# A change to a kernel

A Trainium2 kernel in raw Bass. Each change is traced through the code before it is run; then its result is given, and at the end why.

## The inputs

From the reference program:

~~~python
D_MODEL = 2048
BATCH = 1
SEQ = 256
DEPTH = 2
PLE_DIM = 256
N_EVEN = (DEPTH + 1) // 2
N_ODD = DEPTH // 2
CHUNK = 64
CONV_W = 4
EPS = 1e-6
A_DK = 128
A_WIDTH = D_MODEL // 2
A_HEADS = A_WIDTH // A_DK
A_DV = A_WIDTH // A_HEADS
A_QK = A_HEADS * A_DK
B_WIDTH = D_MODEL // 2
B_BLOCK = 128
B_BLOCKS = B_WIDTH // B_BLOCK
LRU_C = 8.0
C_DK = 128
C_DV = 256
C_WIDTH = D_MODEL
C_HEADS = C_WIDTH // C_DV
C_QK = C_HEADS * C_DK
EVEN_IN = 2 * A_QK + 2 * A_WIDTH + 2 * B_WIDTH
EVEN_MIX = A_WIDTH + B_WIDTH
ODD_IN = 2 * C_QK + 3 * C_WIDTH + 2 * C_HEADS
ODD_MIX = C_WIDTH
N_EVEN_2 = (DEPTH + 1) // 2
N_ODD_2 = DEPTH // 2
N_MEM = 256
ROPE_THETA = 500000.0
ROT_FRAC = 4
Q_BLOCK = 128
MLA_HEADS = 8
MLA_Q_RANK = 512
MLA_KV_RANK = 256
MLA_NOPE = 128
MLA_ROPE = 64
MLA_V = 128
MOBA_HEADS = 8
MOBA_DH = 128
MOBA_BLOCK = 256
MOBA_TOPK = 3
MOBA_QCHUNK = 32
SWA_HEADS = 16
SWA_KV_HEADS = 2
SWA_DH = 64
SWA_WINDOW = 128
DIL_HEADS = 6
DIL_DH = 128
MEM_HEADS = 4
MEM_DH = 128
def setup_inputs(seed=0):
    out = dict(first_inputs(seed))
    for name, value in second_inputs(seed + 1).items():
        if name != "x":
            out[name + "_2"] = value
    return out
def setup_inputs(seed=0):
    import zlib
    import numpy as np
    out = dict(_drawn_inputs(seed))
    spreads = {}
    factors = {'e_norm': 4.604,
     'a_lb_logits': 8.0,
     'a_norm': 7.356,
     'b_conv_b': 3.951,
     'b_b_r': 8.0,
     'b_b_i': 8.0,
     'o_norm': 5.548,
     'c_conv_b': 8.0,
     'c_b_i': 8.0,
     'c_norm': 8.0,
     'ple_norm': 4.487,
     'ev_norm_g_2': 8.0,
     'ev_q_norm_g_2': 8.0,
     'ev_kv_norm_g_2': 8.0,
     'ev_mem_norm_g_2': 8.0,
     'od_norm_g_2': 8.0,
     'od_sinks_2': 48.776,
     'od_mem_norm_g_2': 8.0,
     'final_norm_g_2': 7.852}
    for name, (base, spread) in spreads.items():
        noise = np.random.default_rng([zlib.crc32(name.encode()), seed]).standard_normal(out[name].shape)
        drawn = base * np.exp(spread * noise) if base else spread * noise
        out[name] = __import__('jax').numpy.asarray(drawn.astype(out[name].dtype))
    for name, factor in factors.items():
        out[name] = (out[name] * factor).astype(out[name].dtype)
    return out
~~~

## The kernel

This version passes the check below. Parts that the changes do not touch are left out, as marked.

~~~python
# ... lines 1 to 3 stand in the diff
D = 2048
KD = D // P
EPS = 1e-6
SLOTS = 4
RAW_SLOTS = 8
CELLS_MAX = 4
PACKED = P // 2
NEG = -1.0e30
def stage_table():
# ... lines 13 to 67 left out
def halves_in_turn(st, p, q, units):
    cells = range(len(st.units[q]))
    if len(units) < 4:
        turns = [cells[k:k + st.nb] for k in range(0, len(cells), st.nb)]
        return [(c, half) for turn in turns for half in (HIGH, LOW) for c in turn]
    chunk = units[0] > 0 or len(units) < st.upp or st.name in ("evgate_a", "evgate_b")
# ... lines 74 to 79 stand in the diff
        self.width = row[5] if len(row) > 5 else 0
        self.narrow = self.name in ("ple0", "ple1", "uq", "ukv")
        self.units = [[(k, 0)] for k in range(self.blocks)] if self.width else unit_cells(self.blocks, self.nb)
# ... lines 83 to 128 left out
def build(nc, A, out):
# ... lines 130 to 134 left out
    AX = mybir.AxisListType.X
    ADD, SUB, MUL, MAX = ALU.add, ALU.subtract, ALU.mult, ALU.max
    ds = bass.ds
    ST = stages()
    ctx = ExitStack()
    with ctx:
        def sb(name, shape, dt=F32):
            return ctx.enter_context(nc.sbuf_tensor(name, shape, dt))
        def sem(name):
            return ctx.enter_context(nc.semaphore(name))
# ... lines 145 to 161 left out
        tb = sb("tb", [P, 2, T])
        sq = sb("sq", [P, 2, 2, T])
        sq_sum, sq_own = sq[:, 0, :, :], sq[:, 1, :, :]
        rs = sb("rs", [P, 5, T])
        RS_LAYER, RS_PLE, RS_Q, RS_MEM, RS_FIRST = range(5)
        RS_KV = RS_PLE
        rst = sb("rst", [P, 12])
        RST_X, RST_H1, RST_X2, RST_MEM, RST_KV, RST_X3 = range(0, 12, 2)
# ... lines 170 to 173 left out
        ident = sb("ident", [P, P])
# ... lines 175 to 180 left out
        ps = ctx.enter_context(nc.psum_tensor("ps", [P, 8, 512], F32))
        X = {"xa": xa, "xb": xb, "xs": xs}
# ... lines 183 to 186 left out
        ml_squares, ml_root, ml_y = small[:, 44:46], small[:, 46:48], w[:, 42:44, :]
# ... lines 188 to 222 left out
        gain_loaded, ident_loaded = sem("gain_loaded"), sem("ident_loaded")
        cols_loaded, consts_loaded = sem("cols_loaded"), sem("consts_loaded")
        unit_loaded = [sem(f"unit_loaded{i}") for i in range(RAW_SLOTS)]
        act_rounded, unit_used = sem("act_rounded"), sem("unit_used")
        lo_pool, lo_dve = sem("lo_pool"), sem("lo_dve")
        pair_out = sem("pair_out")
        x_ready = sem("x_ready")
# ... lines 230 to 236 stand in the diff
        out_stored = sem("out_stored")
        out_act, out_dve = sem("out_act"), sem("out_dve")
# ... lines 239 to 256 left out
        cv_pre, cv_sig, cv_done = sem("cv_pre"), sem("cv_sig"), sem("cv_done")
        mg_split = sem("mg_split")
        mg_in, mg_exp, mg_lf, mg_g, mg_gcols, mg_max = (
            sem("mg_in"), sem("mg_exp"), sem("mg_lf"), sem("mg_g"), sem("mg_gcols"), sem("mg_max"))
        ml_s, ml_mask, ml_e, ml_p, ml_o, ml_h, ml_var, ml_std = (
            sem("ml_s"), sem("ml_mask"), sem("ml_e"), sem("ml_p"), sem("ml_o"), sem("ml_h"),
            sem("ml_var"), sem("ml_std"))
        ml_sq, ml_turned, ml_hi = sem("ml_sq"), sem("ml_turned"), sem("ml_hi")
# ... lines 265 to 276 left out
        for name, squares, additions in (("x", 8, 7), ("ple0", 8, 7), ("h1", 8, 7), ("mem", 8, 7), ("ple1", 8, 7),
                                         ("first", 16, 14), ("cq", 2, 1), ("ckv", 1, 0), ("x3", 8, 7)):
# ... lines 279 to 281 left out
        STORED = {name: st.pair0 for name, st in ST.items()}
        GATED = {"evgate_a": ("y2", 0), "evgate_b": ("y2", 4), "odgate": ("y3", 0)}
        ZX_AT, ZX_END, n = {}, {}, 0
        for slot in range(18):
            units = [4, 4, 4, 4, 4, 3, 3, 3, 3][slot % 9]
# ... lines 287 to 299 left out
        class Steps:
            def __init__(self, eng, s):
                self.eng, self.s, self.n = eng, s, 0
            def post(self, ins):
                self.n = self.n + 1
                ins.then_inc(self.s, 1)
# ... lines 306 to 311 left out
        def pairs_loop(eng, count, body, first=0, steps=None, per=0, turn=2):
# ... lines 313 to 326 left out
        def banks(st, par, nb=None):
            at = 6 if st.name == "evkpe" else 2 * ((st.pair0 + par) % 2)
            return slice(at, at + (nb or st.nb))
        def one_bank(st, p):
# ... lines 331 to 336 stand in the diff
        LO_COUNT, n, m = [], 0, 0
        for st_ in ST.values():
# ... lines 339 to 352 left out
        def wait_lo(eng, st, p, q, back=0):
# ... lines 354 to 363 left out
            count = LO_COUNT[st.unit0 + last * st.upp + q]
            eng.wait_ge(lo_dve if mine else lo_pool, (p + before) * each + (count - last * each))
        block = ctx.enter_context(nc.Block())
        @block.sync
        def _(sp):
            def load(st):
                wd = A["w_" + st.name]
                def pair(p, par, units=None):
                    for q in units or range(st.upp):
                        at = sum(st.sizes[:q])
                        slot, _, n, unit, _ = unit_of(st, p, par, q)
# ... lines 375 to 392 left out
            def constants_behind(p):
                if p == 1:
                    sp.dma_start(ident[:], A["ident"]).then_inc(ident_loaded, 16)
# ... lines 396 to 413 left out
        def _(pool):
            def split(st):
                def pair(p, par, units=None):
                    for q in units or range(st.upp):
                        if (not isinstance(p, int) or p >= st.lo_from) and q in st.lo_dve:
                            continue
                        at, slot, n, unit, _ = unit_of(st, p, par, q)
# ... lines 421 to 458 left out
        def _(pe):
            mm = nc.tensor.matmul
            def product(st, p, par, new=None, units=None):
                x, x0 = X[st.x], 4 if st.name in ("ukv", "ukvv") else 0
                pair = st.pair0 + p
# ... lines 464 to 470 stand in the diff
                    behind_key = st.name == "evmem" and isinstance(p, int) and p == 1
# ... lines 472 to 476 left out
                bank = banks(st, par).start
# ... lines 478 to 517 left out
            def products(name, first=0, count=None, new=None, behind=None, peel=1):
                st = ST[name]
                count = st.pairs if count is None else count
# ... lines 521 to 528 left out
            def sums(name):
# ... lines 530 to 533 left out
                mm(ps[:, 7, half * T:half * T + T], ones[:, :], acc[:, 0, :], start=True, stop=True).then_inc(sums_ready, 1)
            pe.wait_ge(ones_set, 1)
            for _ in range(WARM_UP):
                mm(ps[:, 7, 0:P], ones[:, :], ones[:, :], start=True, stop=True)
            for k, (p, q) in enumerate(FRONT):
                if k == 15:
# ... lines 540 to 553 stand in the diff
                    pe.wait_ge(lr_conv, 1)
# ... lines 555 to 558 left out
                for j in range(2):
                    wt = (gs, pt)[j][:, :, :, :].rearrange("p a b c -> p (a b c)")
# ... lines 561 to 572 stand in the diff
                        lru_gates(LR_GATES[(p, q)])
# ... lines 574 to 583 left out
            for g in range(2):
                for level in range(9):
# ... lines 586 to 596 left out
                    for hd in range(4):
                        if level < 8:
                            for tt in range(2):
                                c, size, half = hd * T + tt * P, 2 ** level, P // 2
                                bank, at = 4 + c // 512, c % 512
# ... lines 602 to 629 left out
                pe.wait_ge(pair_out, STORED["einv"] + 2)
                a = level_sums(g)
                for hd in range(4):
                    v = w[:, 16 + 4 * g + hd, :]
                    o = ps[:, 6 + hd // 2, (hd % 2) * T:(hd % 2 + 1) * T]
                    mm(o[:, 0:P], v[:, 0:P], a[:, hd * T:hd * T + P], start=True, stop=True)
                    mm(o[:, P:T], v[:, 0:P], a[:, 1024 + hd * P:1024 + hd * P + P], start=True, stop=False)
                    ins = mm(o[:, P:T], v[:, P:T], a[:, hd * T + P:hd * T + T], start=False, stop=True)
# ... lines 638 to 649 stand in the diff
            tail(0)
            products("oqk", 0, 1, new="h1")
# ... lines 652 to 658 stand in the diff
            gx, gb = (w[:, 33 + i, :] for i in range(2))
# ... lines 660 to 666 stand in the diff
                ins = mm(ps[:, 7, c], gb[:, st_ * P:(st_ + 1) * P], gsel[:, 1, 0:8], start=False, stop=True)
            ins.then_inc(mg_g, 1)
            product(ST["ov"], 1, 1, units=range(4, 16))
            products("ov", 2, peel=2)
            pe.wait_ge(mg_max, 1)
            for st_ in range(2):
                ins = mm(ps[:, 7, 16 + 8 * st_:24 + 8 * st_], w[:, 36, st_ * P:(st_ + 1) * P], gsel[:, 0, 0:8],
# ... lines 674 to 699 stand in the diff
                for kt in range(2):
                    mm(ps[:, 4, kt * T + kt * P:(kt + 1) * T], w[:, 8 + hd, kt * P:(kt + 1) * P], w[:, hd, kt * P:T],
                       start=True, stop=True)
# ... lines 703 to 711 stand in the diff
                for t in range(2):
                    for kt in range(t + 1):
# ... lines 714 to 738 stand in the diff
                for i, hd in enumerate(heads):
# ... lines 740 to 770 left out
            def attend(couples, gate, a, values_ready, memory_ready=None):
# ... lines 772 to 776 left out
                for c, heads in enumerate(couples):
# ... lines 778 to 780 left out
                    else:
                        p, _, last = gate_chunk(couples, c)
# ... lines 783 to 787 left out
            pe.wait_ge(pair_out, STORED["ukv"] + 4)
# ... lines 789 to 795 left out
            pe.wait_ge(pair_out, STORED["evmoba"] + 8)
            attend(MOBA_COUPLES, "evgate_b", 8, STORED["evmobav"] + 2, STORED["evmemq"] + 2)
            products("evout", new="y2")
            products("odin", 0, 1, new="x3")
            sums("x3")
# ... lines 801 to 807 stand in the diff
            products("odmem", new="mem3", peel=2)
            products("odmemv")
            pe.wait_ge(pair_out, STORED["odkey"] + 1)
            pe.wait_ge(h_turned, 4)
            attend(OD_COUPLES, "odgate", 20, STORED["odw"] + 1, STORED["odmemv"] + 1)
# ... lines 813 to 836 left out
        def _(act):
# ... lines 838 to 847 left out
            def rounded(st, p, q, par=None):
                at, slot, n, unit, loads = unit_of(st, p, par, q)
                act.wait_ge(unit_loaded[at], loads)
                if st.name == "odout" and p == st.pairs - 1:
                    af(last_high(q), raw[:, at, 0:n], ACT.Copy).then_inc(act_rounded, 1)
                    return
                if not (isinstance(p, int) and unit < SLOTS):
                    act.wait_ge(unit_used, unit - SLOTS + 1)
                if st.packed:
                    af(packed_halves(slot)[0], raw[:, at, 0:n].rearrange("p (c n) -> p c n", n=PACKED),
                       ACT.Copy).then_inc(act_rounded, 1)
                    return
                af(w_hi[:, slot, 0:n], raw[:, at, 0:n], ACT.Copy).then_inc(act_rounded, 1)
            def stage(name, first=0, count=None, peel=1, behind=None, done=0):
                st = ST[name]
                count = st.pairs if count is None else count
                def pair(p, par):
                    for q in range(st.upp):
                        if not (isinstance(p, int) and p * st.upp + q < done):
                            rounded(st, p, q, par)
                        if behind:
                            behind(p, par, q)
                for p in range(first, first + peel):
                    pair(p, p % st.turn)
                pairs_loop(act, count, pair, first + peel, turn=st.turn)
# ... lines 873 to 897 left out
            def round_h(name, update, j, par, gain):
# ... lines 899 to 908 left out
                else:
                    for b in range(2):
                        ins = af(x[:, ds(j * 2 + b, 1), 0:T], hp[:, b:b + 1, :], ACT.Copy,
                                 scale=cols[:, ds(j * 2 + (COL_AT[gain] + b), 1)])
# ... lines 913 to 915 left out
            def gain_stream(name, j, par, src, gain):
                if not (isinstance(j, int) and j < 2):
                    act.wait_ge(x_ready, j + (XR[name] - 1))
                for b in range(2):
                    ins = af(spare(5 - par)[:, b, :], src[:, b, :], ACT.Copy,
                             scale=cols[:, ds(j * 2 + (COL_AT[gain] + b), 1)])
# ... lines 922 to 924 left out
            def root(name, which):
                act.wait_ge(var_ready, ROOTS[name] + 1)
                af(rs[:, which, :], ps[:, 6, 0:T], ACT.Abs_reciprocal_sqrt).then_inc(std_ready, 1)
# ... lines 928 to 997 left out
            def hgrn_inputs(p, par, q):
# ... lines 999 to 1008 left out
                if 0 <= i < 8:
# ... lines 1010 to 1012 left out
                    af(w[:, 8 + hd, :] if hd >= 4 else gate, gate, ACT.Identity, bias=small[:, 24 + hd:25 + hd],
                       scale=small[:, 32 + hd:33 + hd]).then_inc(hg_forget, 1)
# ... lines 1015 to 1018 left out
            zx, ple0 = ST["einz"], ST["ple0"]
# ... lines 1020 to 1037 left out
            for slot in range(18):
                g, level = divmod(slot, 9)
                for k, (p, q) in enumerate(ZX_AT[slot]):
# ... lines 1041 to 1043 left out
                    if slot == 14 and k == 1:
                        act.wait_ge(pair_out, STORED["einz"] + 6)
# ... lines 1046 to 1057 left out
                if slot == 4:
                    act.wait_ge(pair_out, STORED["einz"] + 2)
                    af(ob[:, 16:20, :], w[:, 24:28, :], ACT.Sigmoid).then_inc(z_sig, 1)
                if slot == 10:
                    act.wait_ge(pair_out, STORED["einz"] + 4)
                    af(ob[:, 28:32, :], ob[:, 32:36, :], ACT.Sigmoid).then_inc(z_sig, 1)
            act.wait_ge(pair_out, STORED["einz"] + 7)
# ... lines 1065 to 1072 left out
            act.wait_ge(pair_out, STORED["einz"] + 8)
# ... lines 1074 to 1107 left out
            def keep_ple(p):
                st = ST["ple1"]
                act.wait_ge(unit_used, st.unit0 + (p + 1) * st.upp)
                act.wait_ge(pair_out, st.pair0 + p)
                act.wait_ge(ml_o, 8)
                af(pl_of(1, p), one_bank(st, p), ACT.Copy).then_inc(pair_out, 1)
            def tail(l, norm, gain):
# ... lines 1115 to 1127 left out
                def gate_norm(p, par, q):
# ... lines 1129 to 1133 left out
                    else:
                        if q == 3:
                            gate_sigmoid(sg, p - 1, 1 - par)
# ... lines 1137 to 1150 stand in the diff
                    for u in range(4, 6):
                        keep_ple(u)
                stage(so.name, behind=out_rounded, peel=8, done=8 if l == 0 else 1)
                stage(sg.name, behind=gate_norm, peel=3)
# ... lines 1155 to 1171 left out
            def conv_sigmoid(p, par):
                act.wait_ge(cv_pre, p * 2 + 2)
                if not (isinstance(p, int) and p < 2):
                    act.wait_ge(cv_done, p - 1)
                af(sm[:, par, :, :], spare(4 + par), ACT.Sigmoid).then_inc(cv_sig, 1)
            def mg_behind(p, par, q):
                if p == 0 and q == 4:
                    conv_sigmoid(7, 1)
                if p == 0 and q == 10:
                    act.wait_ge(mg_in, 1)
                    af(w[:, 37, :], w[:, 37, :], ACT.Exp, scale=-1.0).then_inc(mg_exp, 1)
                if (p, q) == (0, 12):
                    act.wait_ge(cv_done, 8)
# ... lines 1185 to 1194 left out
                if p == 1 and q == 13:
                    act.wait_ge(mg_g, 2)
                    af(small[:, 0:16], ps[:, 7, 0:16], ACT.Copy).then_inc(mg_gcols, 1)
# ... lines 1198 to 1200 left out
            ogz = ST["ogz"]
            def gate_sigmoids(p):
                act.wait_ge(unit_used, ogz.unit0 + (p + 1) * ogz.upp)
                act.wait_ge(rst_ready, 2)
                if p:
                    act.wait_ge(pair_out, STORED["ogz"] + p)
                for t in range(2):
                    ins = af(gs[:, t, :, :].rearrange("p a b -> p (a b)"), ogz_bank(p, t), ACT.Sigmoid,
                             scale=rst[:, RST_H1 + t:RST_H1 + t + 1])
                    if t == 0:
                        step.post(ins)
                ins.then_inc(y_gate, 1)
            def gates_behind(p, par, q):
                if (p, q) == (0, 2):
                    act.wait_ge(mg_m, 1)
                    af(small[:, 16:32], ps[:, 7, 16:32], ACT.Exp, scale=-2.0).then_inc(mg_e, 1)
                if (p, q) == (1, 3):
# ... lines 1218 to 1230 stand in the diff
                    ins = af(xa[:, 2 * hd + cb, 0:T], ps[:, 6, cb * T:(cb + 1) * T], ACT.Copy,
                             scale=col("c_norm", 1, 2 * hd + cb))
                    if cb == 0:
                        step.post(ins)
                ins.then_inc(ml_hi, 1)
            act.wait_ge(cv_done, 8)
# ... lines 1237 to 1258 stand in the diff
                stream("mem2", j, j)
            def memory_stream(j):
# ... lines 1261 to 1277 left out
            def rank_gain(name, j, bank, after):
                act.wait_ge(x_ready, after)
                act.wait_ge(pair_out, STORED["evc"] + j + 1)
# ... lines 1281 to 1332 left out
            def attend(couples, gate, a, then):
# ... lines 1334 to 1346 left out
                for c, heads in enumerate(couples):
                    p, _, last = gate_chunk(couples, c)
# ... lines 1349 to 1436 left out
        def _(dve):
# ... lines 1438 to 1468 left out
            def take(st, p, par, dst, scale):
                tt(dst, sums_of(st, p, par), along(rs[:, scale, :], st.nb), MUL).then_inc(pair_out, 1)
            def store(name, buf, at, scale, first=0, count=None, adding=None, behind=0):
                st = ST[name]
                def pair(p, par):
                    dst = buf[:, ds(p * st.nb + at, st.nb), :]
                    lower(st, p, par)
                    take(st, p, par, dst, scale)
                    if adding:
                        add_squares(adding, p - behind)
                count = st.pairs if count is None else count
                peel = max(first, min(count, st.lo_from)) if st.lo_dve else first
                for p in range(first, peel):
                    pair(p, p % st.turn)
                pairs_loop(dve, count, pair, peel, steps=step, per=2, turn=st.turn)
                dve.wait_ge(pair_out, STORED[name] + count)
# ... lines 1485 to 1490 left out
            def add_squares(name, j):
                at, added, _, _ = NORMS[name]
# ... lines 1493 to 1502 left out
            def lower_x(src, x, kt, count, gain=None):
# ... lines 1504 to 1515 left out
                dve.wait_ge(x_ready, count)
# ... lines 1517 to 1521 left out
            def newton(r, v, t, tell=False):
                step(tt(t, v, r, MUL))
                step(stt(t, t, -0.5, r, MUL, MUL))
                if tell:
                    told[0] += 1
                    stt(r, t, 1.5, r, ADD, MUL).then_inc(rs_ready, 1)
                    dve.wait_ge(rs_ready, told[0])
# ... lines 1529 to 1558 left out
            tt(w[:, 32:34, :], a, tb[:, :, :], ADD).then_inc(pair_out, 1)
# ... lines 1560 to 1583 left out
            def convolve_block(n):
# ... lines 1585 to 1589 left out
                for k in (2, 1):
                    s = 3 - k
# ... lines 1592 to 1600 stand in the diff
                par = (sv.pair0 + p) % 2
                dve.wait_ge(unit_used, sv.unit0 + (p + 1) * sv.upp)
                for t in range(2):
                    at = 0
                    for k, (block, n) in enumerate(runs):
# ... lines 1606 to 1615 left out
            for p in range(12):
                at = 32 + 2 * p if p < 4 else 2 * p - 8
                if p:
                    take(ST["ein"], p, p % 2, w[:, at:at + 2, :], RS_LAYER)
                    dve.wait_ge(pair_out, STORED["ein"] + p + 1)
                if p == 1:
                    dve.wait_ge(pair_out, STORED["ein"] + 1)
                    step(tt(w[:, 32:34, :], w[:, 32:34, :], along(rs[:, RS_LAYER, :], 2), MUL))
                if p == 1:
                    bounds_in()
                if p == 2:
                    for n in range(4):
# ... lines 1628 to 1634 stand in the diff
                        convolve_block(n)
                if p in (5, 7):
                    for n in range(2 * p - 10, 2 * p - 6):
                        dve.wait_ge(lr_act, 2 * n + 2)
# ... lines 1639 to 1644 stand in the diff
                    for c in range(4):
# ... lines 1646 to 1673 left out
            def carried(g, level):
# ... lines 1675 to 1688 left out
                tt(kb[:, :, 0:half], kb[:, :, 0:half], late.to_broadcast(shape), MUL).then_inc(hg_lv_in, 1)
# ... lines 1690 to 1695 left out
            def masked(g, level):
# ... lines 1697 to 1708 left out
                else:
                    cp(am[:, 1024:1536], ps[:, 4, :]).then_inc(hg_masked, 1)
# ... lines 1711 to 1740 left out
            def keep_ple(p):
                st = ST["ple0"]
                dve.wait_ge(unit_used, st.unit0 + (p + 1) * st.upp)
                cp(w[:, 2 * p + 16:2 * p + 18, :], one_bank(st, p)).then_inc(pair_out, 1)
# ... lines 1745 to 1805 left out
            def tail(l, x_h, x_next, gain_next, x_next_buf):
# ... lines 1807 to 1823 left out
                def gate_pair(p, par, pl=w, pl_at=16):
# ... lines 1825 to 1827 left out
                    tt(a, a, tb[:, :, :], ADD).then_inc(gate_sum, 1)
# ... lines 1829 to 1865 left out
            def silu(p, par):
                dve.wait_ge(cv_sig, p + 1)
                tt(w[:, ds(p * 2, 2), :], spare(4 + par), sm[:, par, :, :], MUL).then_inc(cv_done, 1)
                dve.wait_ge(cv_done, p + 1)
            def oqk_pair(p, par):
                take(ST["oqk"], p, par, w[:, ds(p * 2, 2), :], RS_LAYER)
                dve.wait_ge(pair_out, p + (STORED["oqk"] + 1))
# ... lines 1873 to 1887 left out
            a, _ = folded(ogate)
            tt(w[:, 33:34, :], a, along(rs[:, RS_LAYER, :], 1), MUL).then_inc(pair_out, 1)
# ... lines 1890 to 1901 left out
            nc.vector.tensor_tensor_scan(gb, t2, t0, 0.0, MUL, ADD).then_inc(mg_lf, 1)
# ... lines 1903 to 1909 stand in the diff
                    fold_squares("mem")
                dve.wait_ge(unit_used, ST["ov"].unit0 + (p + 1) * ST["ov"].upp)
                for t in range(2):
                    ins = ts(ml_values[:, t, 2 * p:2 * p + 2, 0:T],
                             ps[:, 2 * ((ST["ov"].pair0 + p) % 2) + t, :].rearrange("p (a b) -> p a b", b=T),
# ... lines 1915 to 1918 left out
                if p == 0:
                    dve.wait_ge(mg_g, 1)
                    step(nc.vector.tensor_tensor_scan(gm, t2, ps[:, 6, 0:T], 0.0, MUL, MAX))
                    tt(t0, gm, ps[:, 6, T:2 * T], SUB).then_inc(mg_max, 1)
            dve.wait_ge(mg_max, 1)
            gms = w[:, 35, :]
            tt(rows_of[:, :], ident[:, 0:8], ident[:, ROW_LOW:ROW_LOW + 8], ADD).then_inc(mg_split, 1)
            cp(gm_parts, gms).then_inc(mg_split, 1)
            dve.wait_ge(mg_split, 2)
            tt(gm_parts[ROW_LOW:ROW_LOW + 32, :], gms[0:32, :], gm_parts[0:32, :].bitcast(F32), SUB).then_inc(mg_split, 1)
            dve.wait_ge(mg_split, 3)
# ... lines 1930 to 1932 left out
            def gates(p):
                dve.wait_ge(y_gate, p + 1)
                for t in range(2):
                    z = ogz_bank(p, t)[:, T:2 * T]
                    step(stt(z, z, rst[:, RST_H1 + t:RST_H1 + t + 1], gs[:, t, 1, :], MUL, MUL))
                    ins = tt(ml_gate(p)[:, t, :], z, gs[:, t, 0, :], MUL)
                    if t == 0:
                        step.post(ins)
                ins.then_inc(pair_out, 1)
# ... lines 1942 to 1950 stand in the diff
                    if t == 0:
                        step.post(ins)
                ins.then_inc(ml_h, 1)
                dve.wait_ge(ml_h, hd + 1)
            for hd in range(8):
# ... lines 1956 to 1961 left out
                step.post(stt(pt[:, 0, 0, :], ps[:, 4, 0:T], float(P) ** -0.5, sm[:, 0, 0, :], MUL, MUL))
# ... lines 1963 to 1984 stand in the diff
            fold_squares("x2")
            split_gained("mem2", 0, 0, xb)
            root("first", RS_FIRST, D)
            rf, rl, v, t = rs[:, RS_FIRST, :], rs[:, RS_LAYER, :], ps[:, 6, 0:T], ps[:, 6, T:2 * T]
# ... lines 1989 to 1996 left out
            tt(rl, t, rf, MUL).then_inc(rs_ready, 1)
# ... lines 1998 to 2005 stand in the diff
            def rope_tables(kind, scale, n=1):
                t = rope[:, kind:kind + n, :, :].rearrange("p a b c -> p (a b) c")
                step(tt(t, t, along(rs[:, scale, :], 2 * n), MUL))
# ... lines 2009 to 2031 left out
            for k, at in ((0, 28), (1, 43)):
                half = slice(k * P // 2, (k + 1) * P // 2)
                ins = tt(w[half, at:at + 1, :], own[0:PACKED, :, :], b[0:PACKED, :, :], ADD)
                if k == 0:
# ... lines 2036 to 2042 stand in the diff
            root("cq", RS_Q, 512)
            root("ckv", RS_KV, 256)
# ... lines 2045 to 2047 left out
            for p in range(6):
                dve.wait_ge(unit_used, uq.unit0 + (p + 1) * uq.upp)
                if p < 2:
                    take_rope(uq, p, w[:, 8 + 2 * p:10 + 2 * p, :], 0, 16, one_bank(uq, p))
# ... lines 2052 to 2063 stand in the diff
                for i, hd in enumerate(heads):
                    s4 = small[:, 16 * i:16 * i + 16]
# ... lines 2066 to 2105 left out
            def keep(heads, a):
                if heads[0]["sink"] is not None:
                    dve.wait_ge(at_o, a + 2)
                    cp(w[:, heads[0]["o"], :], ps[:, 6, 0:T]).then_inc(at_done, 2)
                    return
                for i, hd in enumerate(heads):
                    vb, v0, vn, p0 = hd["v"]
                    dve.wait_ge(at_o, a + i + 1)
                    cp(w[p0:p0 + vn, hd["o"], :], ps[p0:p0 + vn, 6 + i, 0:T]).then_inc(at_done, 1)
            gates = [0]
            def gate_scale(st, p, a):
                tt(a, a, along(rs[:, RS_LAYER, :], 2), MUL).then_inc(pair_out, 1)
                dve.wait_ge(pair_out, st.pair0 + p + 1)
            def gate_product(st, p, blocks):
                pair = st.pair0 + p
                dve.wait_ge(g_sig, gates[0] + 1)
# ... lines 2122 to 2129 left out
            def attend(couples, gate, a, x_at, x_count):
# ... lines 2131 to 2134 left out
                for c, heads in enumerate(couples):
                    p, _, last = gate_chunk(couples, c)
# ... lines 2137 to 2198 left out
            for p in range(10):
# ... lines 2200 to 2206 left out
                    at = 2 * p + 2 * int(p > 3)
                    take_rope(odin, p, w[:, at:at + 2, :], int(p > 3), 16 if p > 3 else 8)
# ... lines 2209 to 2215 stand in the diff
                step(nc.vector.transpose(ps[:, 4:6, :].rearrange("p b c -> p (b c)"), of_h))
                rows = of_h.rearrange("p (t b k c) -> p b k t c", t=2, b=2, k=2)
# ... lines 2218 to 2237 left out
            def low_last(*units):
                for q in units:
                    at, _, n, unit, _ = unit_of(odout, 3, 3, q)
# ... lines 2241 to 2278 left out
def _head(qk, v, o, mask, scale, gate=None, sink=None):
# ... lines 2280 to 2310 left out
def constants():
    f = np.float32
    ident = np.eye(P, dtype=f)
# ... lines 2314 to 2319 left out
    def rows(m):
# ... lines 2321 to 2341 left out
        for at in range(0, P, width):
# ... lines 2343 to 2370 left out
    ST = stages()
# ... lines 2372 to 2417 left out
    ukv = i["ev_w_ukv_2"][0].reshape(256, 8, 2, 128)
# ... lines 2419 to 2427 left out
    for name, st in ST.items():
# ... lines 2429 to 2443 left out
~~~

## The check

Each version is built for the chip and then run in the instruction-level simulator with its race detector on. The run must end, and the outputs must be finite and agree with the reference within bounds. A version can fail by a data race, a semaphore race, a deadlock, NaN or inf, wrong values, a read of memory that it has not written, or a refusal by the build. The simulator fills memory that was never written with NaN and refuses most reads of bytes that still belong to an earlier tile.

## Change 1, to the kernel above

~~~diff
--- before.py
+++ after.py
@@ -1,3 +1,4 @@
+import itertools
 import numpy as np
 T = 256
 P = 128
@@ -74,6 +75,10 @@
     listed = isinstance(p, int) and p * st.upp + q in LEAD_UNITS.get(st.name, (0,))
     lead = listed or chunk and q == units[0]
     return LEAD if lead and len(cells) == 4 else [(c, half) for c in cells for half in (HIGH, LOW)]
+GATE_RUNS = [(5, 4, 3)] + 6 * [(4, 4, 3)] + [(2, 0, 0)]
+GATE_AT = list(itertools.accumulate((n for runs in GATE_RUNS for n in runs), initial=48))
+def gate_run(hd, i):
+    return [(n // 16, n % 16) for n in range(GATE_AT[3 * hd + i], GATE_AT[3 * hd + i + 1])]
 class Stage:
     def __init__(self, row, unit0, pair0):
         self.name, self.x, self.blocks, self.pairs, self.nb = row[:5]
@@ -230,7 +235,7 @@
         sq_ready, sq_added, sums_ready = sem("sq_ready"), sem("sq_added"), sem("sums_ready")
         sq_folded = sem("sq_folded")
         var_ready, std_ready = sem("var_ready"), sem("std_ready")
-        rs_ready, turned_ready, rst_ready = sem("rs_ready"), sem("turned_ready"), sem("rst_ready")
+        rs_ready, rst_ready = sem("rs_ready"), sem("rst_ready")
         dve_step, act_step = sem("dve_step"), sem("act_step")
         ones_set = sem("ones_set")
         stream_loaded = [sem("stream_loaded0"), sem("stream_loaded1")]
@@ -331,6 +336,8 @@
             bank = 2 * ((st.pair0 + p // 2) % 2) + p % 2
             if st.name == "ukv":
                 bank = 2 * ((st.pair0 + 1) % 2) + p if p < 2 else 2 + p
+            if (st.name, p) == ("ple1", 2):
+                bank = 4
             return ps[:, bank, :].rearrange("p (a b) -> p a b", b=T)
         def square_sums(name):
             return {"x2": (w[:, 40:42, :], 1), "ckv": (sq_own, 1)}.get(name, (sq_sum, 0))
@@ -464,7 +471,7 @@
                 units = range(st.upp) if units is None else units
                 if st.narrow:
                     if units[0] == 0:
-                        behind = (-3, -2, -2, -2) if st.name == "ukv" else (-1, -1, 0, 0, 1, 2, 3, 4)
+                        behind = (-3, -2, -2, -2) if st.name == "ukv" else (-1, -1, int(st.name == "ple0") - 1, 0, 1, 2, 3, 4)
                         pe.wait_ge(pair_out, st.pair0 + behind[p])
                 elif units[0] == 0 and not (isinstance(p, int) and pair < 2):
                     behind_ple = st.name in ("eout", "oout") and isinstance(p, int) and p == 0
@@ -540,14 +547,6 @@
                     sums("x")
                 product(ST["ein"], p, p, "x" if p == 0 else None, (q,))
             products("ein", 2, 4, peel=2)
-            def turn_scale(n, *which):
-                pe.wait_ge(rs_ready, n)
-                for i, scale in enumerate(which):
-                    for t in range(2):
-                        at = T + 2 * i + t
-                        ins = mm(ps[:, 7, at:at + 1], rs[:, scale, t * P:(t + 1) * P], ident[:, 0:1],
-                                 start=True, stop=True)
-                ins.then_inc(turned_ready, 1)
             def lru_gates(n):
                 if n == 0:
                     pe.wait_ge(lr_w, 32)
@@ -561,12 +560,10 @@
                     ins = mm(ps[:, 4 + n % 4, j * T:(j + 1) * T], wt[:, n * P:(n + 1) * P], ob[:, n, :],
                              start=True, stop=True)
                 ins.then_inc(lr_pre, 1)
-            pe.wait_ge(ident_loaded, 16)
-            turn_scale(1, RS_LAYER)
             ein = ST["ein"]
             for p in range(4, 12):
                 if p == 5:
-                    pe.wait_ge(rst_ready, 1)
+                    pe.wait_ge(rs_ready, 1)
                 for q in range(8):
                     product(ein, p, p % 2, units=(q,))
                     if (p, q) in LR_GATES:
@@ -638,12 +635,10 @@
                 ins.then_inc(hg_o, 1)
             def tail(l):
                 ple = ST[f"ple{l}"]
-                for p in range(8):
+                for p in range(2 if l == 1 else 0, 8):
                     product(ple, p, p % 2, f"p{l}" if p == 0 else None)
                     if l == 0 and p in (2, 4):
                         head_sums(1 + p // 2)
-                    if l == 1 and p == 4:
-                        turn_head(7)
                 products("eout" if l == 0 else "oout", new=f"y{l}", peel=2)
                 sums(f"ple{l}")
                 products(f"gate{l}", new=f"h{2 * l}")
@@ -652,7 +647,6 @@
             sums("h1")
             products("oqk", 1)
             products("ogate")
-            turn_scale(2, RS_LAYER)
             products("ov", 0, 1)
             product(ST["ov"], 1, 1, units=range(4))
             pe.wait_ge(mg_lf, 1)
@@ -660,7 +654,7 @@
             mm(ps[:, 6, 0:T], gsel[:, 0, :], gx, start=True, stop=False)
             mm(ps[:, 6, 0:T], gsel[:, 1, :], gb, start=False, stop=True)
             mm(ps[:, 6, T:2 * T], gsel[:, 1, :], gb, start=True, stop=True).then_inc(mg_g, 1)
-            pe.wait_ge(rst_ready, 2)
+            pe.wait_ge(rs_ready, 2)
             for st_ in range(2):
                 c = slice(8 * st_, 8 * st_ + 8)
                 mm(ps[:, 7, c], gx[:, st_ * P:(st_ + 1) * P], gsel[:, 0, 0:8], start=True, stop=False)
@@ -674,26 +668,15 @@
                          start=True, stop=True)
             ins.then_inc(mg_m, 1)
             ogz = ST["ogz"]
-            for p in range(2):
+            for p in range(3):
                 product(ogz, p, p % 2)
                 if p == 0:
                     pe.wait_ge(mg_gcols, 1)
                     pe.wait_ge(mg_e, 1)
                     sums("mem")
-            def gates_chunk(c):
-                product(ogz, 2 + c // 4, (c // 4) % 2, units=range(4 * (c % 4), 4 * (c % 4) + 4))
-            def turn_head(hd):
-                pe.wait_ge(ml_h, hd + 1)
-                for cb in range(2):
-                    for t in range(2):
-                        ins = nc.tensor.transpose(ps[:, 6, cb * T + t * P:cb * T + (t + 1) * P],
-                                                  ml_y[:, t, cb * P:(cb + 1) * P], ident[:, :])
-                ins.then_inc(ml_turned, 1)
-            pe.wait_ge(pair_out, STORED["ov"] + 4)
-            pe.wait_ge(cv_done, 8)
-            pe.wait_ge(mg_max, 1)
-            pe.wait_ge(mg_split, 3)
-            pe.wait_ge(mg_gcols, 1)
+            def gates_run(hd, i):
+                for p, pieces in itertools.groupby(gate_run(hd, i), key=lambda piece: piece[0]):
+                    product(ogz, p, p % 2, units=[q for _, q in pieces])
             def ml_scores(hd):
                 if hd:
                     pe.wait_ge(ml_h, hd)
@@ -703,9 +686,10 @@
                 mm(ps[:, 5, 0:T], rows_of[:, hd:hd + 1].to_broadcast([P, P]), gm_parts, start=True, stop=True).then_inc(ml_s, 1)
             for hd in range(8):
                 ml_scores(hd)
-                if hd:
-                    turn_head(hd - 1)
-                gates_chunk(3 * hd)
+                gates_run(hd, 0)
+                if hd == 7:
+                    for p in range(2):
+                        product(ST["ple1"], p, p % 2, "p1" if p == 0 else None)
                 pe.wait_ge(ml_p, hd + 1)
                 if hd:
                     pe.wait_ge(x_ready, XR["y1"] + hd)
@@ -714,25 +698,22 @@
                         ins = mm(ps[:, 6 + t, 0:257], pt[:, 0, kt, t * P:(t + 1) * P], ml_values[:, kt, hd, :],
                                  start=(kt == 0), stop=(kt == t))
                 ins.then_inc(ml_o, 1)
-                gates_chunk(3 * hd + 1)
-                gates_chunk(3 * hd + 2)
+                gates_run(hd, 1)
+                gates_run(hd, 2)
             tail(1)
             products("evc", 0, 1, new="x2")
             product(ST["evc"], 1, 1, units=range(2))
             sums("first")
             sums("x2")
             product(ST["evc"], 1, 1, units=range(2, 8))
-            turn_scale(3, RS_LAYER, RS_MEM)
             products("evc", 2, 3)
             products("evkpe")
             products("evmem", new="mem2", peel=2)
             product(ST["evmemv"], 0, 0, units=range(8))
-            pe.wait_ge(rst_ready, 3)
             sums("cq")
             sums("ckv")
             product(ST["evmemv"], 0, 0, units=range(8, 16))
             products("uq", new="cq", peel=6)
-            turn_scale(4, RS_KV)
             products("ukv", new="ckv", peel=4)
             products("ukvv", peel=2)
             def scores(heads, memory_ready):
@@ -801,7 +782,6 @@
             pe.wait_ge(at_done, 20)
             products("odin", 1, peel=0)
             products("odkey")
-            turn_scale(5, RS_LAYER)
             products("odv")
             products("odw")
             products("odmemq", peel=2)
@@ -1137,14 +1117,9 @@
                         if q == 6:
                             round_h(norm, sg.name, p - 1, 1 - par, gain)
                 if l == 1:
-                    for u in range(8):
+                    for u in range(6, 8):
                         rounded(ple, u, 0)
-                        if u == 3:
-                            gate_sigmoids(7)
-                        if u in (4, 5):
-                            keep_ple(u - 4)
-                        if u == 6:
-                            keep_ple(2)
+                        keep_ple(u - 5)
                     keep_ple(3)
                     rounded(so, 0, 0)
                     head_high(7)
@@ -1218,13 +1193,14 @@
                     gate_sigmoids(0)
                 if (p, q) == (1, 6):
                     root("mem", RS_MEM)
-            stage("ogz", count=2, peel=2, behind=gates_behind)
-            def gates_chunk(c, start=0, end=4):
-                p = 2 + c // 4
-                for q in range(4 * (c % 4) + start, 4 * (c % 4) + end):
+                if (p, q) == (2, 3):
+                    gate_sigmoids(1)
+            stage("ogz", count=3, peel=3, behind=gates_behind)
+            def gates_run(hd, i, start=0, end=5):
+                for p, q in gate_run(hd, i)[start:end]:
                     rounded(ogz, p, q)
-                if end == 4 and c % 4 == 0:
-                    gate_sigmoids(p - 1)
+                    if q == 3 and p in (3, 5, 7):
+                        gate_sigmoids(p - 1)
             def head_high(hd):
                 act.wait_ge(ml_turned, hd + 1)
                 for cb in range(2):
@@ -1237,22 +1213,36 @@
             stream("p1", 0, 0)
             act.wait_ge(mg_gcols, 1)
             for hd in range(8):
-                gates_chunk(3 * hd)
+                gates_run(hd, 0)
+                if hd == 7:
+                    for p in range(2):
+                        rounded(ST["ple1"], p, 0)
                 if hd:
                     head_high(hd - 1)
                 act.wait_ge(ml_mask, hd + 1)
                 for kt in range(2):
                     af(sm[:, 0, kt, kt * P:T], sm[:, 0, kt, kt * P:T], ACT.Exp, scale=-1.0,
                        bias=small[:, 8 * kt + hd:8 * kt + hd + 1]).then_inc(ml_e, 1)
-                gates_chunk(3 * hd + 1)
+                gates_run(hd, 1)
+                if hd == 7:
+                    for p in range(2, 4):
+                        rounded(ST["ple1"], p, 0)
+                    gate_sigmoids(7)
+                    for p in range(4, 6):
+                        rounded(ST["ple1"], p, 0)
                 act.wait_ge(ml_o, hd + 1)
                 for t in range(2):
                     step.post(af(pt[:, 1, t, :], ps[:, 6 + t, 0:T], ACT.Square, accum_out=ml_squares[:, t:t + 1]))
                 af(ps[:, 5, T:T + 2], ps[:, 6:8, T:T + 1].rearrange("p a b -> p (a b)"), ACT.Square,
                    scale=float(np.sqrt(EPS))).then_inc(ml_sq, 1)
-                gates_chunk(3 * hd + 2)
+                gates_run(hd, 2, 0, 1)
+                if hd == 7:
+                    keep_ple(0)
                 act.wait_ge(ml_var, hd + 1)
                 af(ml_root, ps[:, 5, T:T + 2], ACT.Abs_reciprocal_sqrt).then_inc(ml_std, 1)
+                gates_run(hd, 2, 1, 3)
+                if hd in (1, 4):
+                    gate_sigmoids({1: 3, 4: 5}[hd])
             tail(1, "first", "ev_norm")
             act.wait_ge(x_ready, XR["p1"] + 1)
             for j in range(2):
@@ -1592,9 +1582,15 @@
                     step(stt(acc[:, s:T], xb_[:, 0:T - s], tap(k), acc[:, s:T], MUL, ADD))
                 step.post(stt(xc[:, 3:T], xb_[:, 0:T - 3], tap(0), acc[:, 3:T], MUL, ADD))
                 cp(xc[:, 0:3], acc[:, 0:3]).then_inc(lr_conv, 1)
-            def turned_scale(n, at, count=2):
-                dve.wait_ge(turned_ready, n)
-                cp(rst[:, at:at + count], ps[:, 7, T:T + count]).then_inc(rst_ready, 1)
+            def turned_scale(n, at, *which):
+                diagonal = tb[:, :, 0:P]
+                for i, scale in enumerate(which):
+                    step(tt(diagonal, rs[:, scale, :].rearrange("p (t c) -> p t c", t=2),
+                            ident[:, :].unsqueeze(1).to_broadcast([P, 2, P]), MUL))
+                    ins = nc.vector.tensor_reduce(rst[:, at + 2 * i:at + 2 * i + 2], diagonal, AX, ADD)
+                    if i < len(which) - 1:
+                        step(ins)
+                ins.then_inc(rst_ready, 1)
                 dve.wait_ge(rst_ready, n)
             def values(name, p, scale, *runs):
                 sv = ST[name]
@@ -1628,7 +1624,6 @@
                         convolve_block(n)
                 if p == 3:
                     bounds_out()
-                    turned_scale(1, RST_X)
                     convolve_block(4)
                 if p == 4:
                     for n in range(5, 8):
@@ -1639,6 +1634,8 @@
                         tt(ig[:, n, :], ps[:, 4 + n % 4, T:2 * T], ob[:, n, :], MUL).then_inc(lr_x, 1)
                 if p == 8:
                     dve.wait_ge(consts_loaded, 16 * 4)
+                    dve.wait_ge(ident_loaded, 16)
+                    turned_scale(1, RST_X, RS_LAYER)
                     step(cp(lvl[:, :, :].rearrange("p a b -> p (a b)"), ob[:, 36:40, :].rearrange("p a b -> p (a b)")))
                     dve.wait_ge(lr_x, 8)
                 if p == 9:
@@ -1903,7 +1900,7 @@
             dve.wait_ge(mg_lf, 1)
             for p in range(4):
                 if p == 0:
-                    turned_scale(2, RST_H1)
+                    turned_scale(2, RST_H1, RS_LAYER)
                 for j in ((), (1, 2), (3, 4, 5, 6), (7,))[p]:
                     add_squares("mem", j)
                 if p == 3:
@@ -1942,9 +1939,22 @@
                 dve.wait_ge(pair_out, STORED["ogz"] + p + 1)
             gates(0)
             root("mem", RS_MEM, D)
+            gates(1)
             def finish(hd):
                 dve.wait_ge(ml_hi, hd + 1)
                 lower_x(spare(6), xa, 2 * hd, XR["y1"] + hd + 1, "c_norm")
+            def turn_head(hd):
+                step(nc.vector.transpose(ps[:, 7, :], ml_y.rearrange("p t c -> p (t c)")))
+                squares = ps[:, 7, :].rearrange("p (t b c) -> p t b c", t=2, b=2)
+                rows = ps[:, 6, :].rearrange("p (b t c) -> p t b c", t=2, b=2)
+                for i in range(4):
+                    for j in range(4):
+                        ins = cp(rows[32 * j:32 * j + 32, :, :, 32 * i:32 * i + 32],
+                                 squares[32 * i:32 * i + 32, :, :, 32 * j:32 * j + 32])
+                        if (i, j) != (3, 3):
+                            step.post(ins)
+                ins.then_inc(ml_turned, 1)
+                dve.wait_ge(ml_turned, hd + 1)
             def gated_head(hd):
                 for t in range(2):
                     ins = stt(ml_y[:, t, :], ps[:, 6 + t, 0:T], ml_root[:, t:t + 1], ml_gate(hd)[:, t, :], MUL, MUL)
@@ -1963,22 +1973,17 @@
                 stt(pt[:, 0, 1, P:T], ps[:, 4, T + P:2 * T], float(P) ** -0.5, sm[:, 0, 1, P:T], MUL,
                     MUL).then_inc(ml_p, 1)
                 if hd == 0:
-                    gates(1)
                     streamed("p1", 0, 0, None, xs, 0)
-                if hd in (1, 4, 5):
-                    gates({1: 2, 4: 4, 5: 5}[hd])
+                if hd not in (1, 4):
+                    gates({0: 2, 2: 3, 3: 4}.get(hd, hd))
                 v, t = ps[:, 5, T:T + 2], ps[:, 5, T + 2:T + 4]
                 dve.wait_ge(ml_sq, hd + 1)
                 step(tt(v, v, ml_floor[:, :, hd], MAX))
                 stt(v, ml_squares, 1.0 / (2 * P), v, MUL, ADD).then_inc(ml_var, 1)
-                if hd in (2, 6):
-                    gates({2: 3, 6: 6}[hd])
                 dve.wait_ge(ml_std, hd + 1)
                 newton(ml_root, v, t)
-                if hd < 7:
-                    gated_head(hd)
-            gates(7)
-            gated_head(7)
+                gated_head(hd)
+                turn_head(hd)
             finish(7)
             tail(1, "h2", "x2", "ev_norm", xa)
             fold_squares("first")
@@ -1998,8 +2003,6 @@
             dve.wait_ge(rs_ready, told[0])
             for p in range(3):
                 store("evc", w, 29, RS_LAYER, p, p + 1)
-                if p == 1:
-                    turned_scale(3, RST_X2, 4)
                 for j in ((1, 2), (3, 4, 5, 6), ())[p]:
                     split_gained("mem2", j, j % 2, xb)
             split_gained("mem2", 7, 1, xb)
@@ -2036,7 +2039,9 @@
                     ins.then_inc(kpe_ready, 1)
             ins.then_inc(pair_out, 1)
             dve.wait_ge(pair_out, kpe.pair0 + 1)
-            store("evmem", w, 35, RS_MEM, 0, 2)
+            store("evmem", w, 35, RS_MEM, 0, 1)
+            turned_scale(3, RST_X2, RS_LAYER, RS_MEM)
+            store("evmem", w, 35, RS_MEM, 1, 2)
             add_squares("cq", 1)
             fold_squares("cq")
             fold_squares("ckv")
@@ -2052,12 +2057,12 @@
                     continue
                 tt(w[:, 2 * p - 4:2 * p - 2, :], one_bank(uq, p), along(rs[:, RS_Q, :], 2), MUL).then_inc(pair_out, 1)
                 dve.wait_ge(pair_out, uq.pair0 + p + 1)
-            turned_scale(4, RST_KV)
             for p in range(4):
                 ukv, at = ST["ukv"], 12 + 2 * p
                 dve.wait_ge(unit_used, ukv.unit0 + (p + 1) * ukv.upp)
                 tt(w[:, at:at + 2, :], one_bank(ukv, p), along(rs[:, RS_KV, :], 2), MUL).then_inc(pair_out, 1)
                 dve.wait_ge(pair_out, ukv.pair0 + p + 1)
+            turned_scale(4, RST_KV, RS_KV)
             for p in range(2):
                 values("ukvv", p, RST_KV, (20 + 4 * p, 4))
             def softmax_in(heads, a):
@@ -2209,7 +2214,7 @@
                 if p == 2:
                     rope_tables(1, RS_LAYER)
             take_rope(ST["odkey"], 0, w[:, 8:9, :], 0, 8)
-            turned_scale(5, RST_X3)
+            turned_scale(5, RST_X3, RS_LAYER)
             def turn_h(g):
                 squares = ps[:, 4:6, :].rearrange("p b (k t c) -> p b k t c", k=2, t=2)
                 of_h = h[:, 4 * g:4 * g + 4, :].rearrange("p a b -> p (a b)")
~~~

### Trace

1. Hunks in order.
- Adds `itertools`, `GATE_RUNS`, `GATE_AT`, `gate_run`.
- Drops semaphore `turned_ready`. `one_bank` sends ple1 pair 2 to PSUM bank 4, and ple1's `behind[2]` becomes -1.
- PE: `turn_scale` and the `ident_loaded` wait go. Two `rst_ready` waits become `rs_ready` waits and a third goes. `turn_head` goes, ogz runs 3 pairs before the heads, five waits are dropped, chunks become `gates_run`, and ple1 pairs 0 and 1 enter head 7.
- ACT: the same regrouping. `gate_sigmoids(1)` is at (2, 3), and ple1 units 0..5 and `keep_ple(0)` are in head 7.
- DVE: `turned_scale` is computed in `tb` with `ident`. `turn_head` uses banks 7 and 6, `gates` is rescheduled, evmem is split, and `turned_scale` 1, 3 and 4 move.

2. Unit coverage. The runs sum to 12 + 6·11 + 2 = 80, and 48 + 80 = 128 = 8·16. `GATE_AT` has 25 entries, and the last index is 3·7+2+1 = 24. Head 0 takes units 48-52, 53-56, 57-59. Head 3 takes 82-85, 86-89, 90-92. Head 7 takes 126, 127. ACT's slices `0,1` and `1,3` cover the third run, and `end=5` covers head 0's five. PE and ACT therefore meet the same sequence.

3. Does splitting by `groupby` miss the bank wait? Head 2's third run is 79, 80, 81: groups [15] of p=4 and [0, 1] of p=5. Head 4's first is [13, 14, 15] of p=5 and [0] of p=6. Every group that opens a pair begins at `units[0] == 0`, so `elif units[0] == 0` still guards the bank.

4. Gate schedule, with banks alternating by pair. DVE runs `gates` 0 and 1 before the heads, 2 at head 0, 3 at 2, 4 at 3, 5 at 5, 6 at 6, 7 at 7. ACT runs sigmoids 2 at unit 51 (head 0), 3 at the end of head 1, 4 at unit 83 (head 3), 5 at the end of head 4, 6 at unit 115 (head 6), and 7 in head 7.
- Sigmoid p waits `STORED["ogz"] + p`, so it needs gates(p-1). Each one is earlier: 4 needs gates(3) of head 2, and 6 needs gates(5) of head 5.
- PE's pair 4 opens at unit 64 (head 1) and needs gates(2), head 0. Pair 5 opens at unit 80, after head 2's `ml_o`, and needs gates(3), which DVE runs after head 2's `ml_p` with sigmoid 3 already posted. Pair 6 (unit 96, head 4) needs gates(4). Pair 7 (unit 112, after head 5's `ml_o`) needs gates(5). There is no cycle.

5. Before the heads: gates(0) needs the early sigmoid 0. `root("mem")` needs ACT's root at (1, 6), and gates(1) needs the sigmoid at (2, 3). PE pair 2 needs only gates(0). The order closes.

6. Dropped PE waits before `ml_scores(0)`. PE's third ogz pair waits for gates(0) through `pair_out`. DVE reaches gates(0) after `dve.wait_ge(mg_split, 3)`, after the ov values, after `mg_max`, and after each `silu` waited on `cv_done`. `mg_gcols` is still waited on at p == 0. All five are implied.

7. Rounding ahead: unit u needs `unit_used` ≥ u-3 relative to `SLOTS = 4`. Unit 52 needs 48 used, and PE consumes 48 once gates(1) is out. In head 7, ple units 0..3 need ogz 124..127, and units 4 and 5 need ple 0 and 1. PE consumes those before `pe.wait_ge(ml_p, hd + 1)`. For units 2 to 5 ACT has posted `ml_e` by then, so it does not block DVE.

8. ple1 banks. Pairs 0 and 1 take the two banks of ogz pair 6, since the pair0 offset of 8 keeps parity. The wait `pair0 - 1` means gates(6), run in head 6. Pair 2 takes bank 4; PE has passed `ml_p` 8, so DVE's last score read of bank 4 is complete. Pair 3 shares ogz pair 7's banks and waits for pair0. Pairs 4 and 5 wait for keeps 0 and 1. Pairs 6 and 7 wait for pair0+3 and pair0+4; pair 7's predecessor in that slot, pair 3, is kept by pair0+4.

9. Does `keep_ple(0)` in ACT's head 7 hang? It waits for `pair_out` ≥ pair0, which is gates(7). DVE runs gates(7) after `ml_p` and before `ml_sq`/`ml_var`; sigmoid 7 is already posted. DVE then needs `ml_std`, which follows the keep. Finite. Gates(7)'s own wait cannot be met by the keep, because the keep waits for gates(7).

10. `turn_head` data. Blockwise transpose gives squares[32i+a, t, b, 32j+c] = y[32i+c, t, b, 32j+a]. The copy puts it at rows[32j+a, t, b, 32i+c], bank 6 column b·256 + t·128 + 32i + c: the full transpose in the old `cb*T + t*P` layout. Each copy has one PSUM input and 4-byte output, which the Trainium skill's PSUM page allows for VectorE.

11. `turn_head` hazards. `gated_head` ends by waiting on `ml_h`, so banks 6 and 7 have been read. ACT's squares are covered by `ml_sq`. Next PE write of banks 6 and 7 waits for `x_ready, XR["y1"] + hd`, raised by `finish` after `ml_hi`. Meanwhile PE writes banks 4 and 5 and the ogz or ple banks. The transpose passes through `step(...)` before the copies, and ACT waits for the last copy on an in-order engine. No bank conflict remains.

12. `turned_scale`. rs holds one row on all partitions; times ident, summed over 128, rst[p, t] = rs[scale, 128t+p], as before. `step` orders product and reduction, and between scales. `rst_ready` rises once per call, 1 to 5. Scales 4 and 5 of `rst` go to X2, 6 and 7 to MEM. DVE waits for `ident_loaded` before the first call. Other users of `tb` in left-out lines cannot be checked; the printed ones are DVE's.

13. Does removing `turn_scale` unguard PSUM? `rs_ready` 1 and 2 follow the newton that used bank 6. evkpe writes bank 6, once guarded by `turn_scale(3)`: its own wait requires evc pairs 0 and 1 stored, and DVE stores them after `dve.wait_ge(rs_ready, told[0])`. `sums("cq")` needs a fold that DVE issues later than the x2 root. ukv's banks 4 and 5 follow the ckv stream, whose `x_ready` PE waits on. Attention follows `STORED["ukv"] + 4`. These close, the `sums` wait lines themselves being left out.

14. evmem split: `store(..., 0, 1)` then `1, 2` uses count as an end, as `store("evc", ..., p, p + 1)` does; final `pair_out` is the same. `turned_scale(3)` waits on no other engine. `turned_scale(4)` still precedes `values("ukvv")`.

15. Left open: where `ml_gate(1)`, `ml_gate(2)` and `ml_gate(4)` lie, now written a head earlier, and the argument order of `tensor_reduce`. Neither is decided by a printed line.

16. Weighing: no fault was found. The riskiest new access is `turn_head` writing banks 7 and 6 between PE's value products; it closes with the `ml_h` wait before and `XR["y1"] + hd` after. The forecast is a pass, with the doubt resting on step 15.

Verdict before the run: it passes the check (chance of passing: 80 in 100).

### Result

The version failed with a data race.

~~~text
PsumBankConflict: PSUM bank conflict (core 0): PE WRITE(ps) and the earlier DVE READ(ps) both use PSUM bank 2, partitions 0-31, and nothing orders them: the earlier instruction is DVE instruction #1065 and engine PE is only synchronized with DVE instructions through #1061.
Prior Instruction I-25405 : DVE TensorScalarPtr wait:S[unit_used]>=784 out=[dt.float32@w_set+9984:[[11264, 128], [256, 4], [1, 128]]] in=[dt.float32@ps_set+1024:[[4096, 128], [1, 512]], dt.float32@rst_set+6:[[12, 128], [1, 1]]] op0=AluOpType.mult reverse0=False op1=AluOpType.bypass reverse1=False apply_transpose=False is_tensor_scalar_addr=False is_scalar_tensor_tensor=False is_tensor_tensor_scan=False negate_second_output=False  update:S[dve_step]++1
Current Instruction I-12056 :  PE Matmult wait:S[lo_pool]>=789 out=[dt.float32@ps_set+1024:[[4096, 128], [1, 256]]] in=[dt.float32r@xs_set:[[3072, 128], [1, 256]], dt.float32r@w_hi_set:[[2048, 128], [1, 128]]] start_tensor_calc=True stop_tensor_calc=False tile_size=(128, 128) tile_position=(0, 0) 
~~~

## Trying a fix

PE writes PSUM bank 2, `ps_set+1024`, while DVE instruction #1065 reads it; PE is synchronized with DVE only through #1061. The read scales by `rst_set+6`, that is `RST_MEM`, so it is likely the `evmemv` values; the write from `xs_set` is likely `uq` pair 2. By `one_bank`, pair 2 uses parity `pair0 + 1`, the same as pair `pair0 - 1`, likely `evmemv`, so it needs `pair_out` at `pair0`. The change's `int(st.name == "ple0") - 1` keeps 0 for ple0 alone and thus gives `uq` -1 too. Its wait then admits the write before `evmemv` is stored. Only ple1 pair 2 was moved to bank 4. The repair is to restore 0 for `uq` and keep -1 for ple1; the table entry does both. The `ukv` tuple is separate and unchanged.

~~~diff
--- before.py
+++ after.py
@@ -472,5 +472,5 @@
                 if st.narrow:
                     if units[0] == 0:
-                        behind = (-3, -2, -2, -2) if st.name == "ukv" else (-1, -1, int(st.name == "ple0") - 1, 0, 1, 2, 3, 4)
+                        behind = (-3, -2, -2, -2) if st.name == "ukv" else (-1, -1, -int(st.name == "ple1"), 0, 1, 2, 3, 4)
                         pe.wait_ge(pair_out, st.pair0 + behind[p])
                 elif units[0] == 0 and not (isinstance(p, int) and pair < 2):
~~~

`uq` pair 2 again waits for `pair_out` at `pair0`, which DVE posts with the last read of the preceding values. ple0 keeps 0, and ple1 keeps -1 with its bank 4, so no other wait changes. DVE posts the `evmemv` values without needing `uq` pair 2, so no cycle arises. The remaining doubt is a later fault hidden by this stop, around `turned_scale` 4 and 5, whose PE-side waits were removed. Chance of passing: 88 in 100.

The patched version passed the check.

The pass confirms that the missing order was that of `uq` pair 2, since for ple0, ple1 and `ukv` the patched line gives the same waits as before. That the reader is `evmemv` rests on `RST_MEM` in the message and on the order of PE's products, because the stage table is left out. The patched version was not run on a chip. The patch cures the fault: PE waits again for the store of the bank's last reader. It gives up no overlap that was safe, since ple1 keeps its -1 and bank 4. The other hunks passed together and were not tested singly.

## Why change 1 failed

A bank may be overwritten only after its last reader, and something must order the two. For `uq` pair 2 that is the wait on the count of stored pairs; for ple1 pair 2 in bank 4 it is PE's earlier wait on `ml_p`. Before the change, the shared entry 0 protected `uq` as well. By the Trainium skill's PSUM page, a TensorE write that meets a VectorE read in one bank and quadrant raises a collision, and the read mostly gets wrong data. On hardware, values could also be wrong if sums are overwritten before being read.

The trace in hindsight. Step 1 read the hunk too narrowly: "ple1's `behind[2]` becomes -1" is true but leaves out uq, and step 8 checked the new wait for ple1 alone. An expression that names ple0 was taken to separate only ple0 from ple1. The printed `self.narrow` line lists four names and `ukv` has its own tuple, so uq takes the changed one.

`one_bank` and the PE line `products("uq", new="cq", peel=6)`, which follows evmemv's last product, allow the shared bank to be worked out before the run, provided that `uq` follows `evmemv` in the left-out stage table too.

Step 13 went from evkpe and `sums("cq")` straight to ukv and skipped uq's banks. Step 16's "no fault was found" therefore does not hold, while what step 8 says of ple1 itself is not contradicted. The doubts in step 15 did not concern the fault.

To carry over. When a wait table shared by several stages is loosened for one of them, evaluate the new entry for every stage that reaches the line. For each, check that the bank's last reader is covered by the count that the wait guarantees or by an earlier wait of the writing engine.
